# A change to a kernel

A Trainium2 kernel in raw Bass. Each change is traced through the code before it is run; then its result is given, and at the end why.

## The inputs

From the reference program:

~~~python
D_MODEL = 1024
BATCH = 1
SEQ = 512
DEPTH = 1
PLE_DIM = 256
EPS = 1e-6
GLA_HEADS = 4
GLA_DK = D_MODEL // 2 // GLA_HEADS
GLA_DV = D_MODEL // GLA_HEADS
GLA_RANK = 16
GLA_TAU = 16.0
GLA_CHUNK = 64
GLA_QK_W = GLA_HEADS * GLA_DK
GLA_V_W = GLA_HEADS * GLA_DV
ATT_GROUPS = ((128, 1), (512, 4), (2048, 16))
ATT_HEADS_PER_GROUP = 4
ATT_HEAD_DIM = 128
N_ATT_GROUPS = len(ATT_GROUPS)
N_ATT_HEADS = N_ATT_GROUPS * ATT_HEADS_PER_GROUP
ATT_W = ATT_HEADS_PER_GROUP * ATT_HEAD_DIM
ATT_BLOCK = 128
REL_BUCKETS = 32
REL_MAX_DIST = 2048
D_FF = 4 * D_MODEL
NEG_INF = -1e30
SPLIT_SIZES = (GLA_QK_W, GLA_QK_W, GLA_V_W, GLA_V_W, GLA_RANK,
               N_ATT_GROUPS * 3 * ATT_W, 2 * D_MODEL)
IN_COLS = sum(SPLIT_SIZES)
DEPTH_2 = 2
CHUNK = 64
A_HEADS = 4
A_WIDTH = D_MODEL
A_HEAD_DIM = A_WIDTH // A_HEADS
CONV_WIDTH = 4
B_HEADS = 8
B_WIDTH = D_MODEL
B_HEAD_DIM = B_WIDTH // B_HEADS
SB_BLOCK = 128
POOL_WINDOWS = (2, 4, 8, 16)
C_GROUPS = len(POOL_WINDOWS)
def setup_inputs(seed=0):
    out = dict(first_inputs(seed))
    for name, value in second_inputs(seed + 1).items():
        if name != "x":
            out[name + "_2"] = value
    return out
def setup_inputs(seed=0):
    import zlib
    import numpy as np
    out = dict(_drawn_inputs(seed))
    spreads = {}
    factors = {'ln1': 2.82,
     'b_a': 2.754,
     'gla_gn': 5.937,
     'ln3': 200.0,
     'post_norm_g_2': 2.889,
     'bias_i_2': 64.0,
     'head_norm_g_2': 4.201,
     'ln2': 7.067,
     'p': 3.075,
     'w_pp': 3.098,
     'w_pg': 4.45}
    for name, (base, spread) in spreads.items():
        noise = np.random.default_rng([zlib.crc32(name.encode()), seed]).standard_normal(out[name].shape)
        drawn = base * np.exp(spread * noise) if base else spread * noise
        out[name] = __import__('jax').numpy.asarray(drawn.astype(out[name].dtype))
    for name, factor in factors.items():
        out[name] = (out[name] * factor).astype(out[name].dtype)
    return out
~~~

## The kernel

This version passes the check below. Parts that the changes do not touch are left out, as marked.

~~~python
from contextlib import ExitStack
import numpy as np
import concourse.bass as bass
from concourse import mybir
F32 = mybir.dt.float32
F32R = mybir.dt.float32r
U32 = mybir.dt.uint32
ACT = mybir.ActivationFunctionType
ALU = mybir.AluOpType
AX = mybir.AxisListType.X
P = 128
SEQ = 512
MT = SEQ // P
D = 1024
KD = D // P
NCOL = 512
# ... lines 17 to 21 left out
ATT_HEADS, HD = 4, 128
# ... lines 23 to 27 left out
SB_HEADS = 8
# ... lines 29 to 33 left out
KEYS = (2 * P, P, P)
# ... lines 35 to 37 left out
    half = REL_BUCKETS // 2
# ... lines 39 to 62 left out
    def slab(name, w, col, row=0, rows=D, banks=MT):
        slabs.append(Slab(name, [w[row + k * P:row + (k + 1) * P, col:col + NCOL] for k in range(rows // P)], banks))
# ... lines 65 to 117 left out
    for half in range(2):
# ... lines 119 to 144 left out
        s.at, s.first, s.bank0, s.used0, s.end = at, first, bank0, used0, bank0 + s.banks
# ... lines 146 to 154 left out
def two_blocks(nc, W, out):
    slabs = plan_slabs(W)
    by_name = {}
# ... lines 158 to 162 left out
    with ctx:
        def sb(name, shape, dt=F32):
            return ctx.enter_context(nc.sbuf_tensor(name, shape, dt))
        def sem(name):
            return ctx.enter_context(nc.semaphore(name))
# ... lines 168 to 192 left out
        scale = sb("scale", [P, MT])
        even_r = sb("even_r", [P, MT])
# ... lines 195 to 206 left out
        work = ctx.enter_context(nc.psum_tensor("work", [P, 4, 512], F32))
        def view(at, *shape):
            n = int(np.prod(shape))
            assert at + n <= ARENA, (at, shape)
            v = arena[:, at:at + n]
            names = "abc"[:len(shape)]
            if len(shape) == 1:
                return v
            return v.rearrange(f"p ({' '.join(names)}) -> p {' '.join(names)}", **{c: k for c, k in zip(names, shape)})
# ... lines 216 to 221 left out
        sb_r_row = nc.alloc_sbuf_tensor_at("sb_r_row", [P, SEQ], F32, offset=sel_at)
# ... lines 223 to 261 left out
        LO_END = LO_AT + LSTM_HEADS
        parts = {name: nc.alloc_sbuf_tensor_at(f"parts_{name}", [LO_END, SEQ], F32R, offset=arena_at + 4 * at)
                 for name, at in (("neg_e", 21528), ("inter", 22040))}
        if_rows = view(16400 + 8 * SEQ, SEQ)[0:2 * LSTM_HEADS, :]
# ... lines 266 to 274 stand in the diff
        PADDED = POOL_PAD + SEQ
        pool_raw, pool_sum, pooled = view(8192, 4, PADDED), view(10304, 2, PADDED), view(12800, 4, SEQ)
        diag_dram = [nc.dram_tensor(f"bias_diag{g}", (4, P * DIAG[g]), F32, kind="Internal") for g in range(3)]
        LN3, GN, HN, BA, PS, CONV_AT = 0, 8, 16, 24, 28, 44
# ... lines 279 to 283 left out
        proj_full, proj_free = sem("proj_full"), sem("proj_free")
        act_hi_ready, act_ready = sem("act_hi_ready"), sem("act_ready")
# ... lines 286 to 321 left out
        conv_tap, conv_done, conv_silu = sem("conv_tap"), sem("conv_done"), sem("conv_silu")
        qk_full, neg_e_full, inter_full, lstm_kt_full = sem("qk_full"), sem("neg_e_full"), sem("inter_full"), sem("lstm_kt_full")
        w_masked, w_ready, s_ready, q_inter = sem("w_masked"), sem("w_ready"), sem("s_ready"), sem("q_inter")
        lstm_kt_ready, lstm_upd_full, lstm_c_ready = sem("lstm_kt_ready"), sem("lstm_upd_full"), sem("lstm_c_ready")
# ... lines 326 to 331 stand in the diff
        out_full, out_squared = sem("out_full"), sem("out_squared")
        stored = sem("stored")
        def counted(fills):
            at, out_ = 0, {}
            for name, n in fills:
                out_[name] = at
                at += n
            return out_
# ... lines 340 to 347 stand in the diff
        def tile(m):
            return slice(m, m + 1)
        SUMS2_AT = {"pre0": 0, "pre1": 1}
        XN_AT = counted([("ln1", 8), ("ln2", 8), ("pre0", 8), ("pre1", 8)])
        def normed_count(name, m, b):
            return XN_AT[name] + (MT * b + m if name == "pre0" else 2 * m + b) + 1
        def end(name, which=-1):
            return by_name[name][which].end
# ... lines 356 to 361 left out
        def wait_used(eng, block):
# ... lines 363 to 365 left out
            elif s.banks and j == s.n - 1:
                eng.wait_ge(proj_full, s.end)
            else:
                eng.wait_ge(block_used, s.used0 + j + 1)
        SB_UNITS = SB_HEADS * MT
        SB_STEPS = SB_UNITS + 2
        def spread(group, n):
# ... lines 373 to 378 stand in the diff
        gla_rest_blocks = [(s, j) for s in (r0, r1) for j in range(s.n)][2:]
        gla_beside = [gla_rest_blocks[2 * n:2 * n + 2] for n in range(NCH - 1)] + [[]]
        probs_beside = spread(by_name["mix_gate"][:2], 3 * ATT_HEADS)
# ... lines 382 to 389 left out
        def _(sp):
# ... lines 391 to 408 left out
            loads = [(rows1[LN3:LN3 + 8, :], W["ln3"].rearrange("a (k p) -> (a k) p", p=P)),
# ... lines 410 to 455 left out
        def _(pool):
# ... lines 457 to 484 left out
            with pool.Fori(0, n_blocks // RING) as turn:
                for slot in range(RING):
                    pool.wait_ge(hi_ready, turn * RING + (slot + 1))
# ... lines 488 to 492 left out
        def _(act):
# ... lines 494 to 514 left out
            def bank(s, c):
                act.wait_ge(proj_full, s.bank0 + c + 1)
                return proj[:, s.phys(c), :]
            def fill_hi(pair, base, n, turn=None, gain=None, src=None, ready=None, after=0, k0=0, beside=None):
                if after:
                    act.wait_ge(proj_full, after)
                sem_, tile = (act_hi_ready, tile_of(pair)) if pair == "act" else (aux_hi_ready, tile_of(pair))
                for k in range(k0, n):
                    hi, _ = tile(k)
                    if turn is not None:
                        act.wait_ge(turned, turn + k + 1)
                        if gain is None:
                            act.copy(hi, work[:, k % 4, :]).then_inc(sem_, 1)
                        else:
                            act.activation(hi, work[:, k % 4, :], ACT.Copy, scale=cols[:, gain + k:gain + k + 1])\
                               .then_inc(sem_, 1)
                    else:
                        act.wait_ge(ready[0], ready[1](k))
                        act.copy(hi, src[:, k, :]).then_inc(sem_, 1)
                    if beside and k >= 3:
                        prepare(beside.first + beside.n + k - 2)
# ... lines 536 to 548 left out
            def half_squared(src, half, ready):
                for m in range(MT):
                    act.wait_ge(ready[0], ready[1] + m + 1)
# ... lines 552 to 564 left out
            def root_of_rest(own, col, part):
                return act.activation(root[:, own:own + 1], stat[:, col:col + 1], ACT.Sqrt, bias=root[:, part:part + 1],
                                      scale=1.0 / D)
# ... lines 568 to 573 left out
            def own_root(src, s, m):
                act.wait_ge(proj_free, s.bank0 + m + 1)
# ... lines 576 to 584 left out
            def token_hi(name, m, s=None):
                if s is not None:
                    act.wait_ge(proj_full, s.bank0 + m + 1)
                for b in range(2):
                    act.wait_ge(turned, TURN_AT[name] + 2 * m + b + 1)
# ... lines 590 to 597 left out
            act.dma_start(ln1_row[0:1, :], W["ln1"]).then_inc(ln1_row_loaded, 16)
# ... lines 599 to 615 left out
            def values_copied(i, s, m):
                act.copy(gla_v[:, m, i * NCOL:(i + 1) * NCOL], bank(s, m)).then_inc(proj_free, 1)
# ... lines 618 to 633 left out
            for pair in range(2):
                heads = slice(2 * pair, 2 * pair + 2)
                act.wait_ge(gate_done, pair + 1)
                act.activation(q_dec[:, heads, :], gla_b[:, heads, :], ACT.Exp, scale=1.0 / GLA_TAU).then_inc(gla_exp, 1)
            prepare(k0.first + 5)
            act.activation(k_in, gla_b, ACT.Exp, scale=-1.0 / GLA_TAU).then_inc(gla_exp, 1)
            act.activation(decay[:, :].rearrange("p (h c) -> p h c", h=4),
                           gla_b.rearrange("p h (c t) -> p h c t", t=CHUNK)[:, :, :, CHUNK - 1],
                           ACT.Exp, scale=1.0 / GLA_TAU).then_inc(gla_exp, 1)
            act.wait_ge(gla_rest, 1)
            act.activation(k_out, gate_l1, ACT.Exp, scale=1.0 / GLA_TAU).then_inc(gla_exp, 1)
# ... lines 645 to 662 left out
            for m in range(MT):
# ... lines 664 to 667 left out
                for s, j in gla_beside[2 * m] + gla_beside[2 * m + 1]:
                    if j == s.n - 1:
                        i = by_name["gla_r"].index(s)
                        for t in range(MT):
                            act.activation(gla_silu[:, t, i * NCOL:(i + 1) * NCOL], bank(s, t), ACT.Silu).then_inc(proj_free, 1)
# ... lines 673 to 701 left out
            def values(g):
                s = by_name[f"att_v{g}"][0]
                ahead(s)
                for m in range(MT):
                    act.copy(att_v[g][:, m, :], bank(s, m)).then_inc(proj_free, 1)
# ... lines 707 to 711 left out
            def mix_gate_out(s, i):
                for c in range(4):
                    act.activation(mix[:, 4 * i + c, :], bank(s, c), ACT.Sigmoid).then_inc(proj_free, 1)
# ... lines 715 to 743 left out
            act.dma_start(ln2_row, bass.AP(W["ln2"].tensor, 0, [[0, P], [1, D]])).then_inc(ln2_row_loaded, 16)
# ... lines 745 to 809 left out
            half_squared(x, 1, (proj_free, downs[-1].bank0)).then_inc(sums_ready, 1)
# ... lines 811 to 813 left out
            for i, s in enumerate(by_name["ple_p"]):
                for m in range(MT):
                    act.copy(ple_pp[:, m, i * NCOL:(i + 1) * NCOL], bank(s, m)).then_inc(proj_free, 1)
# ... lines 817 to 819 left out
            def embedding_gate(s, m, n):
                if n >= 4:
                    act.wait_ge(ple_done, n - 3)
                act.activation(ple_sig[:, n % 4, :], bank(s, m), ACT.Sigmoid, scale=rstd[:, m:m + 1]).then_inc(proj_free, 1)
# ... lines 824 to 861 left out
            def first_tap(n):
                for c in range(4):
                    at, i = n // 2, n % 2
                    act.wait_ge(proj_free, conv_slabs[n].bank0 + c + 1)
                    tap = CONV_AT + (CONV - 1) * 16 + 8 * at + 4 * i + c
                    act.activation((lstm_q, lstm_k)[at][:, 4 * i + c, :], conv_raw[:, c, :], ACT.Copy,
                                   scale=cols[:, tap:tap + 1]).then_inc(conv_tap, 1)
# ... lines 869 to 878 left out
            def convolved(n):
                for c in range(4):
                    act.wait_ge(conv_done, 4 * n + c + 1)
                    t = (lstm_q, lstm_k)[n // 2][:, 4 * (n % 2) + c, :]
                    act.activation(t, t, ACT.Silu).then_inc(conv_silu, 1)
            k0, k1 = by_name["lstm_k"]
# ... lines 885 to 893 left out
            act.activation(row["emt"], row["emt"], ACT.Exp, scale=-1.0).then_inc(lstm_exps, 1)
# ... lines 895 to 908 left out
            for h in range(LSTM_HEADS):
# ... lines 910 to 919 left out
                for s, j in heads_beside[h + 1]:
                    if j == s.n - 1:
                        i = by_name["lstm_v"].index(s)
                        for m in range(MT):
                            act.activation(v4[:, m, 2 * i:2 * i + 2, 0:LSTM_HD],
                                           bank(s, m).rearrange("p (h c) -> p h c", h=2), ACT.Copy,
                                           scale=even_r[:, m:m + 1]).then_inc(proj_free, 1)
            n = 0
            act.preload_act_table_set("sigmoid_and_others")
            for s in by_name["lstm_o"]:
                ahead(s)
                for m in range(MT):
                    if n >= 2:
                        act.wait_ge(lstm_gated, n - 1)
                    act.activation(gate_tmp[:, n % 2, :], bank(s, m), ACT.Sigmoid, scale=even_r[:, m:m + 1]).then_inc(proj_free, 1)
# ... lines 935 to 939 left out
            for s in by_name["lstm_z"]:
                ahead(s)
                for m in range(MT):
                    if n >= 2:
                        act.wait_ge(ya_ready, n - 1)
                    act.activation(gate_tmp[:, n % 2, :], bank(s, m), ACT.Silu, scale=even_r[:, m:m + 1]).then_inc(proj_free, 1)
                    n += 1
            ahead(by_name["sb_q"][0])
            fill_hi("aux", AUX_AT["ya"], KD, turn=TURN_AT["ya"], gain=HN, beside=by_name["sb_k"][0])
            ahead(by_name["sb_k"][0])
            ahead(by_name["sb_v"][0])
            def log_terms(u):
# ... lines 952 to 958 left out
                step(act.activation(l_, l_, ACT.Exp, scale=-1.0))
# ... lines 960 to 964 left out
            def weights_copied(u):
                nk = (u % MT + 1) * P
                act.wait_ge(sb_at_full, u + 1)
                if u >= 2:
                    act.wait_ge(sb_o_full, u - 1)
                act.copy(sb_at[:, u % 2, 0:nk], work[:, 2, 0:nk]).then_inc(sb_at_ready, 1)
            def sb_values_copied(half):
                s = by_name["sb_v"][half]
# ... lines 973 to 985 stand in the diff
                gated_ahead = 1 <= i <= SB_UNITS and any(s.name == "sb_z" and j == s.n - 1 for s, j in beside[i - 1])
                if gated_ahead:
                    weights(i - 1)
                if 2 <= i < SB_STEPS:
                    weights_copied(i - 2)
                if i < SB_UNITS:
                    log_terms(i)
                if 1 <= i <= SB_UNITS and not gated_ahead:
                    weights(i - 1)
                for s, j in [x_ for later in beside[i:i + 3] for x_ in later]:
                    prepare(s.first + j + 1)
                for s, j in beside[i]:
                    if j == s.n - 1 and s is by_name["sb_v"][1]:
# ... lines 999 to 1012 stand in the diff
            next_root(0)
            own_root(y, s, 1)
            token_hi("pre1", 0, s)
            next_root(1)
            prepare(z0.first + 2)
            token_hi("pre1", 1, s)
# ... lines 1019 to 1024 left out
            token_hi("pre1", 2, s)
            token_hi("pre1", 3, s)
            prepare(z0.first + KD)
            act.preload_act_table_set("silu_and_others")
            for i, s in enumerate(by_name["odd_z"]):
                ahead(s)
                for c in range(4):
                    act.activation(odd_z[:, 4 * i + c, :], bank(s, c), ACT.Silu).then_inc(proj_free, 1)
# ... lines 1033 to 1035 left out
            for g, s in enumerate(by_name["pool_in"]):
                ahead(s)
                for c in range(4):
                    if g:
                        act.wait_ge(pool_done, 4 * (g - 1) + c + 1)
                    act.copy(pool_raw[:, c, POOL_PAD:PADDED], bank(s, c)).then_inc(proj_free, 1)
                if g + 1 == len(POOL_WINDOWS):
                    fill_hi("act", ACT_AT["mixa"], KD, src=odd_z, after=end("pool_in"),
                            ready=(proj_free, lambda k: by_name["pool_mix"][k // 4].bank0 + k % 4 + 1))
# ... lines 1045 to 1049 left out
                for c in range(4):
# ... lines 1051 to 1053 left out
                    elif c == 1:
# ... lines 1055 to 1057 left out
            fill_hi("aux", AUX_AT["mixb"], KD, src=odd_z[:, KD:2 * KD, :], after=end("pool_mix"),
                    ready=(proj_free, lambda k: by_name["pool_mix"][2 + k // 4].bank0 + k % 4 + 1))
# ... lines 1060 to 1068 left out
            step(mean_part(slice(0, MT), slice(2 * MT, 3 * MT)))
            for m in range(MT):
                act.activation(squares[:, MT + m, :], bank(s1, m), ACT.Square, accum_out=stat[:, MT + m:MT + m + 1])\
# ... lines 1072 to 1077 left out
        def _(vec):
            steps = [0]
            def step(ins):
                steps[0] += 1
                ins.then_inc(vec_step, 1)
                vec.wait_ge(vec_step, steps[0])
# ... lines 1084 to 1089 stand in the diff
                    hi, lo = tile_of(pair)(k)
                    vec.wait_ge(hi_sem, base + k + 1)
                    v = work[:, k % 4, :] if turn else src[:, k, :]
                    if gain is None:
                        vec.tensor_tensor(lo, v, hi.bitcast(F32), ALU.subtract).then_inc(sem_, 1)
                    else:
                        vec.scalar_tensor_tensor(lo, v, cols[:, gain + k:gain + k + 1], hi.bitcast(F32),
                                                 ALU.mult, ALU.subtract).then_inc(sem_, 1)
# ... lines 1098 to 1106 left out
            def second_scale(name, which=ALL):
                vec.wait_ge(root2_ready, SUMS2_AT[name] + which.start + 1)
                second = slice(MT + which.start, MT + which.stop)
                step(vec.reciprocal(rstd[:, second], root[:, second]))
            def add_to_x(s, i, m):
                xm = x[:, m, i * NCOL:(i + 1) * NCOL]
                vec.tensor_tensor(xm, xm, bank(s, m), ALU.add).then_inc(proj_free, 1)
            def normed(name, m, src, by, gains):
                for half in range(2):
                    h_ = slice(half * NCOL, (half + 1) * NCOL)
                    vec.scalar_tensor_tensor(normed_x[name][:, m, h_], src[:, m, h_], by, gains[:, h_], ALU.mult, ALU.mult)\
                       .then_inc(x_normed, 1)
            def token_lo(name, m):
                for b in range(2):
                    k, t = slice(4 * b, 4 * b + 4), slice(m * P, (m + 1) * P)
                    vec.wait_ge(act_hi_ready, ACT_AT[name] + 2 * m + b + 1)
                    vec.tensor_tensor(act_lo[:, k, t], work[:, 2 * (m % 2) + b, :].rearrange("p (k t) -> p k t", t=P),
                                      act_hi[:, k, t].bitcast(F32), ALU.subtract).then_inc(act_ready, 1)
            def normed_ln1(m):
                step(token_scale("ln1", tile(m)))
# ... lines 1127 to 1130 left out
                    vec.scalar_tensor_tensor(normed_x["ln1"][:, m, h_], x[:, m, h_], rstd[:, m:m + 1], proj[:, 2 + half, :],
                                             ALU.mult, ALU.mult).then_inc(x_normed, 1)
# ... lines 1133 to 1217 left out
            def gla_gate(i):
                s = by_name["gla_r"][i]
                for m in range(MT):
                    vec.wait_ge(proj_free, s.bank0 + m + 1)
# ... lines 1222 to 1308 left out
            def through_gate(s, first):
                for c in range(4):
                    t = mix[:, first + c, :]
                    vec.tensor_tensor(t, t, bank(s, c), ALU.mult).then_inc(proj_free, 1)
            def mixed(s, first):
                for c in range(4):
                    t, u = mix[:, first + c, :], mix[:, KD + first + c, :]
                    vec.wait_ge(proj_free, s.bank0 + c + 1)
# ... lines 1317 to 1331 left out
                step(token_scale("ln2", tile(m)))
# ... lines 1333 to 1380 left out
            token_scale("ln3").then_inc(gate_scale_ready, 1)
            fill_lo("act", ACT_AT["ln3"], KD, turn=True, gain=LN3, k0=4)
            def embedded(i, m):
                s, n = by_name["ple_gate"][i], i * MT + m
                part = slice(i * NCOL, (i + 1) * NCOL)
                vec.wait_ge(proj_free, s.bank0 + m + 1)
# ... lines 1387 to 1390 left out
                vec.tensor_tensor(normed_x["pre0"][:, m, part], xm, even_row[:, part], ALU.mult).then_inc(x_normed, 1)
# ... lines 1392 to 1415 left out
            vec.scalar_tensor_tensor(scale[:], stat[:, ALL], EPS, scale[:], ALU.mult, ALU.add).then_inc(scale_ready, 1)
# ... lines 1417 to 1427 left out
            def raw_rows(n):
                s = (by_name["lstm_q"] + by_name["lstm_k"])[n]
                for c in range(4):
                    if n:
                        vec.wait_ge(conv_done, 4 * (n - 1) + c + 1)
                    vec.tensor_tensor(conv_raw[:, c, :], bank(s, c), even_r_row, ALU.mult).then_inc(proj_free, 1)
            def convolve(n, c):
                at, i = n // 2, n % 2
                s = (by_name["lstm_q"] + by_name["lstm_k"])[n]
                u, o_ = conv_raw[:, c, :], (lstm_q, lstm_k)[at][:, 4 * i + c, :]
                vec.wait_ge(proj_free, s.bank0 + c + 1)
# ... lines 1439 to 1525 left out
            for m in range(MT):
                for h in range(H):
                    vec.wait_ge(proj_full, core.bank0 + 4 * m + h + 1)
# ... lines 1529 to 1547 left out
            for i, s in enumerate(by_name["lstm_o"]):
                for m in range(MT):
                    vec.wait_ge(proj_free, s.bank0 + m + 1)
# ... lines 1551 to 1555 left out
            for i, s in enumerate(by_name["lstm_z"]):
                for m in range(MT):
                    vec.wait_ge(proj_free, s.bank0 + m + 1)
# ... lines 1559 to 1565 left out
            def queries(half):
                s = by_name["sb_q"][half]
                for h in range(4):
                    vec.scalar_tensor_tensor(sb_q[half][:, h, :], bank(s, h), HD ** -0.5, sb_r_row[:], ALU.mult, ALU.mult)\
                       .then_inc(proj_free, 1)
            def keys(half):
                s = by_name["sb_k"][half]
                for h in range(4):
                    vec.tensor_tensor(sb_k[half][:, h, :], bank(s, h), sb_r_row[:], ALU.mult).then_inc(proj_free, 1)
            def terms(u):
                nk = (u % MT + 1) * P
                z, l_ = work[:, u % 2, 0:nk], sb_l[:, u % 2, 0:nk]
                own = slice(nk - P, nk)
# ... lines 1579 to 1581 left out
                ones = one_col[:, 0:1].to_broadcast([P, nk])
                step(vec.tensor_tensor_scan(l_[:, ::-1], ones, l_[:, ::-1], 0.0, ALU.mult, ALU.add))
                step(vec.tensor_tensor(l_, z, l_, ALU.subtract))
                vec.tensor_tensor(l_[:, own], l_[:, own], before_neg[:], ALU.add).then_inc(sb_t, 1)
# ... lines 1586 to 1602 stand in the diff
            for i in range(SB_STEPS + 1):
                if i >= 3:
# ... lines 1605 to 1610 stand in the diff
                    if s is by_name["sb_q"][1]:
# ... lines 1612 to 1628 stand in the diff
                    vec.wait_ge(proj_free, end(first))
                vec.wait_ge(post_loaded, 32)
                s0, s1 = by_name[second]
                def added(s, i, m):
                    part = slice(i * NCOL, (i + 1) * NCOL)
                    vec.tensor_tensor(y[:, m, part], y[:, m, part], bank(s, m), ALU.add).then_inc(proj_free, 1)
                def summed(s, i, m):
                    part = slice(i * NCOL, (i + 1) * NCOL)
                    vec.wait_ge(proj_free, s.bank0 + m + 1)
                    step(vec.tensor_tensor(y_gain[:, m, part], y[:, m, part],
                                           post_row[0 if name == "post0" else 1][:, part], ALU.mult))
                def into_x(m):
                    step(token_scale(name, tile(m)))
                    for half, done in ((0, x_half), (1, x_final)):
                        h_ = slice(half * NCOL, (half + 1) * NCOL)
                        vec.scalar_tensor_tensor(x[:, m, h_], y_gain[:, m, h_], rstd[:, m:m + 1], x[:, m, h_], ALU.mult, ALU.add)\
                           .then_inc(done, 1)
                def next_normed(m):
                    second_scale("pre1", tile(m))
                    normed("pre1", m, x, rstd[:, MT + m:MT + m + 1], pre1_row)
                if name == "post1":
# ... lines 1650 to 1652 left out
                    for m in range(MT):
                        vec.wait_ge(out_squared, MT + m + 1)
                        step(vec.tensor_tensor(y_gain[:, m, NCOL:D], bank(s1, m), post_row[1][:, NCOL:D], ALU.mult))
# ... lines 1656 to 1695 left out
            for g, s in enumerate(by_name["pool_in"]):
# ... lines 1697 to 1699 left out
                for c in range(4):
                    if g and c == 3 - g:
                        pool_mixed(g - 1)
                    vec.wait_ge(proj_free, s.bank0 + c + 1)
# ... lines 1704 to 1720 left out
        def _(pe):
# ... lines 1722 to 1725 left out
            def natural(m):
                return slice(m * P, (m + 1) * P)
            def by_stride(z):
                return slice(z, SEQ, 4)
            def slab_block(s, j, kind, pair, k, tokens, wait_bank):
                slot = (s.first + j) % RING
                hi, lo = tile_of(pair)(k)
                wh, wl = w_hi[:, slot, :], w_lo[:, slot, :]
                for c in range(4):
                    if j == 0:
                        wait_bank(c)
                    f = slice(c * P, (c + 1) * P)
                    t = tokens(c)
                    a, b = ((hi[:, t], lo[:, t]), (wh, wl)) if kind == "tokens" else ((wh[:, f], wl[:, f]), (hi, lo))
                    ins = three(proj[:, c, :], *a, *b, j == 0, j == s.n - 1)
                    if j == s.n - 1:
                        ins.then_inc(proj_full, 1)
                ins if j == s.n - 1 else ins.then_inc(block_used, 1)
            def slab(s, kind, pair="act", ready=None, tokens=natural, k0=0, before=None):
                for j in range(s.n):
                    if before:
                        before(j)
                    pe.wait_ge(lo_ready, s.first + j + 1)
                    if ready:
                        pe.wait_ge(ready[0], ready[1] + k0 + j + 1)
                    def wait_bank(c):
                        if s.need[c]:
                            pe.wait_ge(proj_free, s.need[c])
                    slab_block(s, j, kind, pair, k0 + j, tokens, wait_bank)
            def slab_by_banks(s, pair, groups, before=None, tokens_ready=None, more=False):
                assert [c for group in groups for c in group] == list(range(s.banks))
                for group in groups:
                    for j in range(s.n):
# ... lines 1759 to 1764 left out
                        for c in group:
                            if j == 0 and s.need[c] and not more:
                                pe.wait_ge(proj_free, s.need[c])
                            if j == 0 and tokens_ready:
                                pe.wait_ge(act_ready, ACT_AT[tokens_ready] + 2 * (c + 1))
# ... lines 1770 to 1777 left out
            def features_by_half(s, name, before):
                for half in range(2):
                    t = slice(half * 2 * P, (half + 1) * 2 * P)
                    for j in range(s.n):
# ... lines 1782 to 1784 left out
                        if j == 0:
                            pe.wait_ge(act_ready, ACT_AT[name] + 4 * (half + 1))
# ... lines 1787 to 1797 left out
            def turn_tokens(name, m):
                for b in range(2):
                    pe.wait_ge(x_normed, normed_count(name, m, b))
                    if m >= 2:
                        pe.wait_ge(act_ready, ACT_AT[name] + 2 * (m - 2) + b + 1)
# ... lines 1803 to 1806 left out
            def slabs_of(name, kind, pair="act", ready=None, skip=0):
# ... lines 1808 to 1810 left out
                if slabs[s0.at - 1].banks % 4:
                    pe.wait_ge(proj_free, s0.bank0)
                if ready:
                    pe.wait_ge(ready[0], ready[1] + KD)
                with pe.Fori(0, len(ss)) as i:
                    for j in range(s0.n):
                        pe.wait_ge(lo_ready, i * s0.n + (s0.first + j + 1))
                        slab_block(s0, j, kind, pair, j, natural,
                                   lambda c: pe.wait_ge(proj_free, i * 4 + (s0.bank0 + c - 3)))
# ... lines 1820 to 1829 left out
            def turn_tile(src, k, ready_sem, base):
                if k >= 4:
                    pe.wait_ge(ready_sem, base + k - 3)
                for m in range(MT):
                    ins = pe.transpose(work[:, k % 4, m * P:(m + 1) * P], src[:, m, k * P:(k + 1) * P], ident[:])
                ins.then_inc(turned, 1)
            def ahead_of(tile):
                def before(k):
                    for t in range(0 if k == 0 else k + 2, min(k + 3, KD)):
                        tile(t)
                return before
            def turn(src, ready_sem, base):
                return ahead_of(lambda k: turn_tile(src, k, ready_sem, base))
            def early_tiles(name, at):
                def before(c, j):
# ... lines 1845 to 1847 left out
            def late_tiles(name, at):
                def before(half, j):
# ... lines 1850 to 1852 left out
            def ready_act(name):
                return act_ready, ACT_AT[name]
# ... lines 1855 to 1890 left out
            for h in range(GLA_HEADS):
                pe.wait_ge(proj_free, by_name["gla_k"][0].bank0 + h + 1)
# ... lines 1893 to 1895 left out
            def gla_r_block(s, j):
                pe.wait_ge(lo_ready, s.first + j + 1)
                slab_block(s, j, "tokens", "act", j, natural, lambda c: pe.wait_ge(proj_free, s.need[c]))
# ... lines 1899 to 1906 left out
            pe.wait_ge(proj_free, end("gla_v"))
# ... lines 1908 to 1937 left out
            for g in range(3):
# ... lines 1939 to 1946 left out
                for h in range(ATT_HEADS):
                    pe.wait_ge(proj_free, sk.bank0 + h + 1)
                    if g == 0 and h >= 2:
                        pe.wait_ge(biased, h - 1)
                    for z in range(4):
                        q_ = att_q[:, h, natural(z)]
                        if g == 0:
                            k0 = max(z - 1, 0) * P
                            n_ = P if z == 0 else 2 * P
                            o_ = work[:, 2 * (h % 2) + z // 2, (z % 2) * 2 * P:(z % 2) * 2 * P + n_]
# ... lines 1957 to 1978 left out
            def probs_turned(u):
                h, g = u // 3, u % 3
                pe.wait_ge(p_scaled, u + 1)
                if g == 0:
                    if h:
                        pe.wait_ge(pt_copied[2], h)
                    for at, (z, kb) in enumerate(pairs):
                        k0 = z * KEYS[0] + (0 if kb < z else P)
# ... lines 1987 to 1995 left out
            def values_weighted(u):
# ... lines 1997 to 2000 left out
                if u == 2:
                    pe.wait_ge(proj_free, end("att_v2"))
# ... lines 2003 to 2009 left out
            for u in range(12):
                if u + 1 < 12:
                    probs_turned(u + 1)
                for s, j in probs_beside[u]:
                    pe.wait_ge(lo_ready, s.first + j + 1)
                    slab_block(s, j, "features", "act", j, natural, lambda c: pe.wait_ge(proj_free, s.need[c]))
# ... lines 2016 to 2021 left out
                    turn_tile(gla_o, t, act_ready, ACT_AT["gla"])
# ... lines 2023 to 2032 left out
            features_by_half(ups[0], "ln2", late_tiles("ln2", [4, 6]))
            slab(ups[1], "features")
            down_pair(0)
            with pe.Fori(0, LOOP_TURNS) as i:
                for at, s in enumerate(LOOP_SLABS):
                    t = at // 3
                    for j in range(s.n):
# ... lines 2040 to 2042 left out
                        slab_block(s, j, "tokens" if at % 3 else "features", f"aux{(1 + t) % 2}" if at % 3 else "act", j,
                                   natural, lambda c: pe.wait_ge(proj_free, i * LOOP_BANKS + s.need[c]))
# ... lines 2045 to 2049 left out
            def turned_x(s, tiles):
                pe.wait_ge(proj_free, s.end)
                for k in tiles:
                    turn_tile(x, k, act_ready, ACT_AT["ln3"])
# ... lines 2054 to 2076 left out
            k0, k1 = by_name["lstm_k"]
            slab(k0, "features")
            pe.wait_ge(lstm_exps, 4)
            pe.wait_ge(act_ready, ACT_AT["pre0"] + KD)
# ... lines 2081 to 2088 left out
            def blocks_beside(todo, kind):
                for s, j in todo:
                    pe.wait_ge(lo_ready, s.first + j + 1)
                    slab_block(s, j, kind, "act", j, natural, lambda c: pe.wait_ge(proj_free, s.need[c]))
# ... lines 2093 to 2145 left out
            slabs_of("lstm_o", "tokens")
            slabs_of("lstm_z", "tokens")
            slab(by_name["sb_q"][0], "features")
            pe.wait_ge(ya_ready, 2 * MT)
            pe.wait_ge(lstm_c_ready, 8 * (MT - 1))
            slab(by_name["sb_k"][0], "features", before=turn(lstm_h, aux_ready, AUX_AT["ya"]))
            slab(by_name["sb_v"][0], "tokens")
            pe.wait_ge(aux_ready, AUX_AT["ya"] + KD)
            def scores(u):
                half, h, nk = u // 16, u % 16 // MT, (u % MT + 1) * P
                if u % 16 == 0:
                    pe.wait_ge(proj_free, by_name["sb_k"][half].end)
                if u >= 2:
                    pe.wait_ge(sb_t, u - 1)
                pe.matmul(work[:, u % 2, 0:nk], sb_q[half][:, h, natural(u % MT)], sb_k[half][:, h, 0:nk],
                          start=True, stop=True).then_inc(sb_z_full, 1)
            def weights_turned(u):
# ... lines 2163 to 2165 left out
                for kb in range(u % MT + 1):
                    ins = pe.transpose(work[:, 2, natural(kb)], sb_l[:, u % 2, natural(kb)], ident[:])
                ins.then_inc(sb_at_full, 1)
            def values(u):
                half, h, n_ = u // 16, u % 16 // MT, u % MT + 1
                if u % 16 == 0:
                    pe.wait_ge(proj_free, by_name["sb_v"][half].end)
                pe.wait_ge(sb_at_ready, u + 1)
# ... lines 2174 to 2202 stand in the diff
            ins_, mixes = by_name["pool_in"], by_name["pool_mix"]
            def mix_group(g):
                slab(mixes[g], "features", pair=f"aux{g % 2}", ready=(aux_ready, AUX_AT["pool"] + 4 * g))
            slab(ins_[0], "features")
            for g in range(1, len(POOL_WINDOWS)):
                slab(ins_[g], "features")
                mix_group(g - 1)
            def out_slab(s, pair, banks, free=None, ready=None, more=False):
                for j in range(s.n):
                    pe.wait_ge(lo_ready, s.first + j + 1)
                    if ready:
                        pe.wait_ge(ready[0], ready[1] + j + 1)
                    slot = (s.first + j) % RING
                    hi, lo = tile_of(pair)(j)
                    for c in range(MT):
                        if free and j == 0:
                            pe.wait_ge(proj_free, free[c])
                        t = natural(c)
# ... lines 2221 to 2227 left out
            out_slab(out0[0], "act", work, ready=ready_act("mixa"))
            mix_group(len(POOL_WINDOWS) - 1)
            out_slab(out0[1], "act", proj, free=out1[1].need)
            out_slab(out1[0], "aux", work, ready=(aux_ready, AUX_AT["mixb"]), more=True)
            slab_by_banks(out1[1], "aux", ONE_BY_ONE, more=True)
_INS = ["x", "p", "ln1", "w_in", "w_a2", "b_a", "gla_gn", "w_o_gla", "w_o_attn", "w_out", "ln2", "w_mlp1", "w_mlp2",
# ... lines 2234 to 2256 left out
~~~

## The check

Each version is built for the chip and then run in the instruction-level simulator with its race detector on. The run must end, and the outputs must be finite and agree with the reference within bounds. A version can fail by a data race, a semaphore race, a deadlock, NaN or inf, wrong values, a read of memory that it has not written, or a refusal by the build. The simulator fills memory that was never written with NaN and refuses most reads of bytes that still belong to an earlier tile. The race detector takes semaphore waits and drains, with what follows from them, as order. Queue order serves between TensorE's matmuls and transposes, except in the row-tile case below; on another engine it does not order a compute instruction's write after an earlier compute instruction's read, whatever the distance. It also counts as data races, when nothing orders them, two engines on one PSUM bank and 32-partition quadrant, reads included; two matmuls from different row tiles of one tiling mode into one bank and quadrant; and two Pool instructions in which different Q7 cores both read or both write the same 16 partitions, the cores being counted from each operand's start partition. A wait on an engine's compute instruction covers its earlier compute instructions. Most reads of SBUF or PSUM bytes last written under another tensor's name are refused, padding included.

## Change 1, to the kernel above

~~~diff
--- before.py
+++ after.py
@@ -266,9 +266,9 @@
         lstm_reset = view(21008, SEQ)
         lstm_h, gate_tmp = view(4096, MT, D), view(17408, 2, SEQ)
         sb_q, sb_k = [view(8192, 4, SEQ), view(4096, 4, SEQ)], [view(10240, 4, SEQ), view(6144, 4, SEQ)]
-        sb_v, sb_o = [view(12288, MT, SEQ), view(14336, MT, SEQ)], view(0, MT, D)
+        sb_v, sb_o = [view(12288, MT, SEQ), view(14336, MT, SEQ)], view(0, SB_HEADS, SEQ)
         sb_l, sb_at = view(16384, 2, SEQ), view(17408, 2, SEQ)
-        sb_gate = view(12288, MT, SEQ)
+        sb_gate = view(12288, 4, SEQ)
         y, y_gain = view(8192, MT, D), view(0, MT, D)
         post_row = [view(16384, D), view(17408, D)]
         odd_z = view(0, 16, SEQ)
@@ -326,6 +326,7 @@
         lstm_gated, ya_ready = sem("lstm_gated"), sem("ya_ready")
         sb_z_full, sb_abs, sb_l1, sb_t, sb_a = sem("sb_z_full"), sem("sb_abs"), sem("sb_l1"), sem("sb_t"), sem("sb_a")
         sb_at_full, sb_at_ready, sb_o_full, sb_o_copied = sem("sb_at_full"), sem("sb_at_ready"), sem("sb_o_full"), sem("sb_o_copied")
+        sb_gate_ready = sem("sb_gate_ready")
         yb_ready, post_loaded = sem("yb_ready"), sem("post_loaded")
         pre1_loaded = sem("pre1_loaded")
         pool_done = sem("pool_done")
@@ -340,8 +341,7 @@
         ACT_AT = counted([("ln1", 8), ("gla", 8), ("mix", 8), ("ln2", 8), ("ln3", 8), ("pre0", 8), ("yb", 8),
                           ("pre1", 8), ("mixa", 8)])
         AUX_AT = counted([("att", 4), ("mlp", 4 * (D_FF // NCOL)), ("p", 2), ("ya", 8), ("pool", 16), ("mixb", 8)])
-        TURN_AT = counted([("ln1", 8), ("gla", 8), ("ln2", 8), ("p", 2), ("ln3", 8), ("pre0", 8), ("ya", 8), ("yb", 8),
-                           ("pre1", 8)])
+        TURN_AT = counted([("ln1", 8), ("gla", 8), ("ln2", 8), ("p", 2), ("ln3", 8), ("pre0", 8), ("ya", 8), ("pre1", 8)])
         SUMS_AT = counted([("ln3", 1), ("ln_f", 1)])
         ROOT_AT = counted([("ln1", MT), ("ln2", MT), ("ln3", 1), ("ln_f", 1), ("post0", MT), ("post1", MT)])
         ALL = slice(0, MT)
@@ -373,6 +373,7 @@
             todo = [(s, j) for s in group for j in range(s.n)]
             return [todo[len(todo) * i // n:len(todo) * (i + 1) // n] for i in range(n)]
         beside = spread(slabs[by_name["sb_q"][1].at:by_name["even_out0"][1].at + 1], SB_STEPS + 1)
+        z_end = [i for i in range(SB_STEPS + 1) for s, j in beside[i] if s.name == "sb_z" and j == s.n - 1]
         heads_beside = spread(by_name["lstm_v"], LSTM_HEADS + 1)
         r0, r1 = by_name["gla_r"]
         gla_front = [(r0, 0), (r0, 1)]
@@ -973,13 +974,12 @@
                 for m in range(MT):
                     act.activation(sb_v[half][:, m, :], bank(s, m), ACT.Copy, scale=even_r[:, m:m + 1]).then_inc(proj_free, 1)
             def gates(i):
-                s = by_name["sb_z"][i]
-                act.wait_ge(sb_o_full, SB_UNITS // 2)
-                for m in range(MT):
-                    if i:
-                        act.wait_ge(yb_ready, m + 1)
-                    act.activation(sb_gate[:, m, :], bank(s, m), ACT.Silu, scale=even_r[:, m:m + 1]).then_inc(proj_free, 1)
+                for c in range(4):
+                    act.wait_ge(proj_free, by_name["sb_z"][i].bank0 + c + 1)
+                    act.activation(sb_gate[:, c, :], sb_gate[:, c, :], ACT.Silu).then_inc(sb_gate_ready, 1)
                 act.preload_act_table_set("natural_log_exp_and_others")
+            def yb_hi(k0, n):
+                fill_hi("act", ACT_AT["yb"], n, src=sb_o, ready=(yb_ready, lambda k: k + 1), after=end("sb_z"), k0=k0)
             sb_values_copied(0)
             act.preload_act_table_set("natural_log_exp_and_others")
             for i in range(SB_STEPS + 1):
@@ -999,14 +999,15 @@
                         sb_values_copied(1)
                     elif j == s.n - 1 and s.name == "sb_z":
                         gates(by_name["sb_z"].index(s))
+                if i > z_end[1]:
+                    k = i - z_end[1] - 1
+                    yb_hi(k, k + 1)
             ahead(by_name["even_out0"][1])
-            fill_hi("act", ACT_AT["yb"], 2, turn=TURN_AT["yb"], after=end("sb_z"))
-            act.wait_ge(yb_ready, 2 * MT)
+            yb_hi(SB_STEPS - z_end[1], KD)
             for r in range(2):
                 act.dma_start(post_row[r], bass.AP(W["post_norm_g_2"].tensor, r * D, [[0, P], [1, D]]))\
                    .then_inc(post_loaded, 16)
             act.dma_start(pre1_row, bass.AP(W["pre_norm_g_2"].tensor, D, [[0, P], [1, D]])).then_inc(pre1_loaded, 16)
-            fill_hi("act", ACT_AT["yb"], KD, turn=TURN_AT["yb"], k0=2, beside=by_name["even_out1"][0])
             halves_squared(y, by_name["even_out1"])
             s, z0 = by_name["even_out1"][1], by_name["odd_z"][0]
             own_root(y, s, 0)
@@ -1084,6 +1085,8 @@
             def bank(s, c):
                 vec.wait_ge(proj_full, s.bank0 + c + 1)
                 return proj[:, s.phys(c), :]
+            def natural(m):
+                return slice(m * P, (m + 1) * P)
             def fill_lo(pair, base, n, turn=False, gain=None, src=None, k0=0):
                 hi_sem, sem_ = (act_hi_ready, act_ready) if pair == "act" else (aux_hi_ready, aux_ready)
                 for k in range(k0, n):
@@ -1586,17 +1589,25 @@
             def output(u):
                 h, blk = u // MT, u % MT
                 vec.wait_ge(sb_o_full, u + 1)
-                vec.tensor_copy(sb_o[:, blk, h * HD:(h + 1) * HD], work[:, 3, 0:HD]).then_inc(sb_o_copied, 1)
-            def gated(i):
-                vec.wait_ge(sb_o_copied, SB_UNITS // 2 * (i + 1))
-                for m in range(MT):
-                    vec.wait_ge(proj_free, by_name["sb_z"][i].bank0 + m + 1)
-                    o_ = sb_o[:, m, i * NCOL:(i + 1) * NCOL]
-                    vec.tensor_tensor(o_, o_, sb_gate[:, m, :], ALU.mult).then_inc(yb_ready, 1)
+                vec.tensor_copy(sb_o[:, h, natural(blk)], work[:, 3, 0:P]).then_inc(sb_o_copied, 1)
+            def gates_scaled(i):
+                s = by_name["sb_z"][i]
+                vec.wait_ge(sb_o_full, SB_UNITS // 2)
+                for c in range(4):
+                    if i:
+                        vec.wait_ge(yb_ready, c + 1)
+                    vec.tensor_tensor(sb_gate[:, c, :], bank(s, c), sb_r_row[:], ALU.mult)\
+                       .then_inc(proj_free, 1)
+            def gated(h):
+                vec.wait_ge(sb_o_copied, MT * (h + 1))
+                vec.wait_ge(sb_gate_ready, h + 1)
+                vec.tensor_tensor(sb_o[:, h, :], sb_o[:, h, :], sb_gate[:, h % 4, :], ALU.mult).then_inc(yb_ready, 1)
             def first_half_out(name, i):
                 s = by_name[name][i]
                 for m in range(MT):
                     vec.tensor_copy(y[:, m, i * NCOL:(i + 1) * NCOL], bank(s, m)).then_inc(proj_free, 1)
+            GATED_AT = {z_end[0] + 1: (0, 1), z_end[0] + 2: (2, 3), z_end[1] + 1: (4, 5), z_end[1] + 2: (6,)}
+            assert all(MT * (max(hs) + 1) <= i - 2 for i, hs in GATED_AT.items())
             queries(0)
             fill_lo("aux", AUX_AT["ya"], KD, turn=True, gain=HN)
             keys(0)
@@ -1605,6 +1616,11 @@
                     output(i - 3)
                 if i < SB_UNITS:
                     terms(i)
+                for h in GATED_AT.get(i, ()):
+                    gated(h)
+                if i > z_end[1]:
+                    k = i - z_end[1] - 1
+                    fill_lo("act", ACT_AT["yb"], k + 1, src=sb_o, k0=k)
                 for s, j in beside[i]:
                     if j < s.n - 1:
                         continue
@@ -1612,17 +1628,16 @@
                         queries(1)
                     elif s is by_name["sb_k"][1]:
                         keys(1)
-                    elif s is by_name["sb_z"][0]:
-                        gated(0)
+                    elif s.name == "sb_z":
+                        gates_scaled(by_name["sb_z"].index(s))
                     elif s is by_name["even_out0"][0]:
                         first_half_out("even_out0", 0)
-            gated(1)
-            fill_lo("act", ACT_AT["yb"], 2, turn=True)
+            gated(7)
+            fill_lo("act", ACT_AT["yb"], 7, src=sb_o, k0=SB_STEPS - z_end[1])
             first_half_out("even_out0", 1)
+            fill_lo("act", ACT_AT["yb"], KD, src=sb_o, k0=7)
             def layer_out(name, first, second):
-                if name == "post0":
-                    fill_lo("act", ACT_AT["yb"], KD, turn=True, k0=2)
-                else:
+                if name == "post1":
                     pool_mixed(3)
                     fill_lo("aux", AUX_AT["mixb"], KD, src=odd_z[:, KD:2 * KD, :])
                 if name == "post0":
@@ -2174,29 +2189,22 @@
                 if u:
                     pe.wait_ge(sb_o_copied, u)
                 for kb in range(n_):
-                    ins = pe.matmul(work[:, 3, 0:HD], sb_at[:, u % 2, natural(kb)], sb_v[half][:, kb, h * HD:(h + 1) * HD],
+                    ins = pe.matmul(work[:, 3, 0:P], sb_v[half][:, kb, h * HD:(h + 1) * HD], sb_at[:, u % 2, natural(kb)],
                                     start=(kb == 0), stop=(kb == n_ - 1))
                 ins.then_inc(sb_o_full, 1)
             for i in range(SB_STEPS + 1):
                 if i < SB_UNITS:
                     scores(i)
-                if i == SB_STEPS:
-                    pe.wait_ge(yb_ready, MT)
-                    pe.wait_ge(sb_o_copied, SB_UNITS - 1)
-                    for k in range(2):
-                        turn_tile(sb_o, k, act_ready, ACT_AT["yb"])
                 for s, j in beside[i]:
                     pe.wait_ge(lo_ready, s.first + j + 1)
-                    slab_block(s, j, "features" if s.name in ("sb_q", "sb_k") else "tokens",
+                    slab_block(s, j, "features" if s.name in ("sb_q", "sb_k", "sb_z") else "tokens",
                                "aux" if s.name == "even_out0" else "act", j, natural,
                                lambda c: pe.wait_ge(proj_free, s.need[c]))
                 if 1 <= i <= SB_UNITS:
                     weights_turned(i - 1)
                 if 2 <= i < SB_STEPS:
                     values(i - 2)
-            pe.wait_ge(yb_ready, 2 * MT)
-            slab(by_name["even_out1"][0], "tokens", ready=ready_act("yb"),
-                 before=ahead_of(lambda k: turn_tile(sb_o, k, act_ready, ACT_AT["yb"]) if k >= 2 else None))
+            slab(by_name["even_out1"][0], "tokens", ready=ready_act("yb"))
             slab_by_banks(by_name["even_out1"][1], "act", LAST_TWO, before=early_tiles("pre1", [(2, 2), (2, 6)]))
             features_by_half(by_name["odd_z"][0], "pre1", late_tiles("pre1", [6, 7]))
             slabs_of("odd_z", "features", skip=1)
~~~

### Trace

1. Hunks in order.
- Views: `sb_o` becomes `view(0, SB_HEADS, SEQ)`, still words 0..4096. `sb_gate` keeps 12288..14336.
- New semaphore `sb_gate_ready`.
- `TURN_AT` loses `yb`, so `pre1` moves down by 8.
- `z_end` lists the steps at which the `sb_z` slabs end.
- Scalar: `gates` does Silu in place on `sb_gate`; `yb_hi` copies `sb_o` into `act_hi`, from the loop and after it. The wait `yb_ready, 2 * MT` and the `beside=` argument go.
- Vector: `natural`, `output` into `[feature, head, token]`, `gates_scaled`, `gated(h)`, `GATED_AT` with an assert, and `fill_lo` from `sb_o`.
- TensorE: operands swapped in `values`, `sb_z` as "features", `yb` turns and their waits gone.

2. Matmul. `pe.matmul(work[:, 3, 0:P], sb_v[half][:, kb, h*HD:...], sb_at[:, u % 2, natural(kb)])`. The Trainium skill's TensorE page gives lhsT.T @ rhs. The stationary operand is [keys, 128 features] and the moving one [keys, 128 queries], so the result is [features, queries], 512 bytes in one bank. `start` and `stop` are unchanged. `output(u)` stores to `sb_o[:, h, natural(blk)]`: u=0 words 0..128, u=17 head 4 block 1, u=31 head 7 block 3. `work[3]` reuse is still held by `sb_o_copied, u`. Closed.

3. Gate layout. As "features", weights are stationary and bank c is columns c*128.., which is head 4i+c for half i. `gated(h)` multiplies `sb_o[:, h, :]` by `sb_gate[:, h % 4, :]`: heads match. Scale: `even_r[:, m:m+1]` per token becomes `sb_r_row[:]` along tokens. `keys` uses exactly that row as the norm scale of a feature-layout slab of the same input, while `sb_v` uses `even_r`; the two are the same scale in two layouts. Is `sb_r_row` still intact at the second z slab? It lies at `sel_at`, whose lines are left out; no printed line writes there in this phase.

4. Where are the z slabs? The plan is left out. Seven slabs of 8 blocks over 35 steps put ends at 4, 9, 14, 19, 24, 29, 34. If z held slots four and five, `z_end` would be [19, 24]; then the assert at i=25 would ask 24 <= 23 and the fill k would run to 9. If `even_out0[0]` stands before the second z slab, `z_end[1]` is 29: i=30 asks 24 <= 28, i=31 asks 28 <= 29, and k runs 0..4 in the loop, 5..7 after it. Is that order possible with `y`? `y` covers 8192..12288. The list gives `sb_q = [8192, 4096]` and `sb_k = [10240, 6144]`, so `y` covers only the first-half q and k, dead after u=15. An early `even_out0[0]` is therefore legal. The constants fit 29 throughout, but the slab list itself is not printed. The following steps take 29.

5. `gates_scaled(0)` writes 12288.., the bytes of `sb_v[0]`. It waits `sb_o_full, 16`, the last matmul of u=15, which TensorE issues in step 17, before step 19. No cycle, and the overwrite is ordered. `sb_v[1]` starts at 14336 and is untouched.

6. `sb_gate` chain. Vector writes c and increments `proj_free`; Scalar waits `bank0 + c + 1`, does Silu in place and increments `sb_gate_ready`; `gated(h)` waits h+1 and increments `yb_ready`. Second half: `yb_ready, c + 1` precedes the rewrite. Those counts come from `gated(0..3)` in the two steps after `z_end[0]`, before `z_end[1]`. Heads 4..7 wait for 5..8, met only by `gates(1)`. Closed.

7. Does moving the `proj_free` increments of `sb_z` to Vector mix increments? Scalar frees `sb_v[1]`. The next slab's first block waits for each bank's `need`, so its `proj_full` comes after all those frees, and Vector's frees come after that. Subsequent frees in this stretch are all Vector's. Ordered.

8. Same-engine reads on Vector. `gated(h)` reads what `output` wrote, behind `sb_o_copied, MT * (h + 1)`: h=0 asks 4, h=5 asks 24 with 28 issued at i=30, h=6 asks 28 with 29 issued at i=31, h=7 asks 32 after the loop. `fill_lo` reads `sb_o[:, k]` after `act_hi_ready`, which Scalar raises only after `yb_ready, k + 1`. Closed through that chain.

9. Mutual waiting in the loop. At i=30 Vector does `output(27)`, `terms(30)`, `gated(4)`, `gated(5)`, then waits for Scalar's copy k=0, at the end of Scalar's step 30. Scalar before it needs `sb_at_full` 29, `sb_t` 30 (from `terms(29)`), and block preparation that depends on TensorE. TensorE's step 30 needs `sb_t` 29 and `sb_o_copied` 28, which `output(27)` has given. At i=34, k=4 asks `yb_ready` 5, long met. After the loop `gated(7)` precedes `fill_lo` k=5,6, Scalar does k=5,6,7, and `even_out0[1]` drains before k=7. No cycle.

10. `act_hi` overwrite: `after=end("sb_z")` waits for the last matmul of the final z slab. TensorE completes in program order, earlier users of the "act" pair are past, and `even_out0` reads "aux". `act_lo` follows by `act_hi_ready`. `even_out1[0]` waits `act_ready` at yb + j + 1, eight increments for eight blocks.

11. Removed turns. `TURN_AT` drops 8 and TensorE drops eight `turned` increments; `pre1` counts agree. The `pre1` turns write `work` after `x_normed`, following Vector's last reads of banks 0, 1 and 3; Scalar's bank 2 copy is covered by `sb_at_ready`. Closed.

12. Removed `act.wait_ge(yb_ready, 2 * MT)` stood before DMAs into `post_row` (16384..18432, over `sb_l` and `sb_at`). The final `yb_hi` waits `yb_ready` 8, after `gated(7)`, after `sb_o_copied` 32, after the last value matmul and the earlier transposes. Same protection.

13. `y_gain` at 0..4096 covers `sb_o`. Scalar's reads end before `act_hi_ready`; Vector's own `fill_lo` reads precede the `added` increments of `proj_free` that `summed` waits for, and a wait on an instruction covers its earlier ones. Ordered.

14. Removed `beside=by_name["even_out1"][0]` had prepared the first blocks of `even_out1[1]`. Can Scalar now wait on a block it never prepared? `halves_squared(y, by_name["even_out1"])` receives the slabs, but its body and `ahead` are left out. `prepare` is called elsewhere with target counts, which suggests that a later call catches up. No printed line shows a hang.

15. Weighing. Layout, gate buffer, semaphore counts and overlays close on printed lines. Two open risks remain: the hidden slab order behind the assert, and preparation for `even_out1[1]`. Neither shows a fault. The riskiest new access is the rewrite of `sb_gate` for the second half, closed by `vec.wait_ge(yb_ready, c + 1)`. The forecast is that the version passes.

Verdict before the run: it passes the check (chance of passing: 80 in 100).

### Result

The version passed the check. It also gave the right result on a Trainium2 chip.

## Why change 1 passed

A near version deadlocked:

~~~text
DeadlockException: Deadlock detected!
simulate(): machine quiescent with 36 timeline(s) still parked — deadlock:
  core 0 I-1142: parked on SemWait { wait: SyncWait { sync_type: semaphore, id: 115, ant_name: Some("lo_ready"), wait_mode: sem_ge_imm, wait_value: Some(485), wait_reg: None }, receive_overhead_ns: 0 }
  core 0 I-14111: parked on SemWait { wait: SyncWait { sync_type: semaphore, id: 118, ant_name: Some("proj_free"), wait_mode: sem_ge_imm, wait_value: Some(293), wait_reg: None }, receive_overhead_ns: 29 }
[cut]
~~~

From that version to this one:

~~~diff
--- before.py
+++ after.py
@@ -327,5 +327,5 @@
         sb_z_full, sb_abs, sb_l1, sb_t, sb_a = sem("sb_z_full"), sem("sb_abs"), sem("sb_l1"), sem("sb_t"), sem("sb_a")
         sb_at_full, sb_at_ready, sb_o_full, sb_o_copied = sem("sb_at_full"), sem("sb_at_ready"), sem("sb_o_full"), sem("sb_o_copied")
-        sb_z_scaled, sb_gate_ready = sem("sb_z_scaled"), sem("sb_gate_ready")
+        sb_gate_ready = sem("sb_gate_ready")
         yb_ready, post_loaded = sem("yb_ready"), sem("post_loaded")
         pre1_loaded = sem("pre1_loaded")
@@ -976,5 +976,5 @@
             def gates(i):
                 for c in range(4):
-                    act.wait_ge(sb_z_scaled, 4 * i + c + 1)
+                    act.wait_ge(proj_free, by_name["sb_z"][i].bank0 + c + 1)
                     act.activation(sb_gate[:, c, :], sb_gate[:, c, :], ACT.Silu).then_inc(sb_gate_ready, 1)
                 act.preload_act_table_set("natural_log_exp_and_others")
@@ -1598,5 +1598,5 @@
                         vec.wait_ge(yb_ready, c + 1)
                     vec.tensor_tensor(sb_gate[:, c, :], bank(s, c), sb_r_row[:], ALU.mult)\
-                       .then_inc(sb_z_scaled, 1)
+                       .then_inc(proj_free, 1)
             def gated(h):
                 vec.wait_ge(sb_o_copied, MT * (h + 1))
~~~

The easiest place to break was the release of the `sb_z` banks. In the kernel before the change, Scalar read each bank once and released it in the same `ACT.Silu` instruction, with `.then_inc(proj_free, 1)`. Now Vector reads the bank in `gates_scaled`, and Scalar's Silu only touches `sb_gate` in SBUF. So here Vector's read carries the release: `vec.tensor_tensor(sb_gate[:, c, :], bank(s, c), sb_r_row[:], ALU.mult).then_inc(proj_free, 1)`. The same count tells Scalar that bank c has been scaled, through `bank0 + c + 1`.

The near version put that increment on `sb_z_scaled`. Scalar was still served, but `proj_free` fell short by four per z slab, while `need`, `bank0` and `end` still count every bank. A later `pe.wait_ge(proj_free, s.need[c])` could then never be met. The message shows one instruction parked on `proj_free` at 293 and one on `lo_ready` at 485. The `lo_ready` wait is likely a consequence, with preparation stalled behind the projection; the message names no engine for either.

The deciding rule comes from the code: every bank of a slab that a later `proj_free` wait counts owes exactly one `proj_free`, given by its reader. The new same-engine reads are held by `sb_o_copied`, `sb_gate_ready` and `act_hi_ready`.

The trace in hindsight. The forecast was right. Steps 6 and 7 decided it: they follow the moved `proj_free` increments from Scalar to Vector and show both that the banks are freed and that the increments stay ordered. Step 7 does not spell out that dropping them would stall the projection, which is what the near run shows. Step 4 rested on a guessed slab order, with the first `even_out0` slab before the second z slab; the build passed its assert, which rules out [19, 24] but does not print the order. Step 3 rested on left-out lines for `sb_r_row`, and step 14 on those for `halves_squared` and `ahead`; the pass settles both doubts for this version.

To carry over. When the read of a PSUM bank moves to another engine, check that the new reader's instruction also raises the semaphore that counts freed banks, once per bank, because later waits are absolute totals.
